# A change to a kernel

A Trainium2 kernel in raw Bass for eight cores. Each change is traced through the code before it is run; then its result is given, and at the end why.

## The inputs

From the reference program:

~~~python
D_MODEL = 1024
BATCH = 2
SEQ = 8192
DEPTH = 1
PLE_DIM = 256
N_HEADS = 4
NOPE_DIM = 128
ROPE_DIM = 64
V_DIM = 128
QK_DIM = NOPE_DIM + ROPE_DIM
Q_LORA = 256
KV_LORA = 128
ATTN_WIDTH = N_HEADS * V_DIM
CONV_WIDTH = D_MODEL - ATTN_WIDTH
CONV_K = 3
ROPE_THETA = 10000.0
RMS_EPS = 1e-6
Q_BLOCK = 128
NEG_INF = -1e30
IN_WIDTHS = (Q_LORA, KV_LORA, ROPE_DIM, ATTN_WIDTH,
             CONV_WIDTH, CONV_WIDTH, CONV_WIDTH, CONV_WIDTH)
IN_TOTAL = Q_LORA + KV_LORA + ROPE_DIM + ATTN_WIDTH + 4 * CONV_WIDTH
def setup_inputs(seed: int = 0) -> dict:
    key = jax.random.key(seed)
    ks = jax.random.split(key, 20)
    f32 = jnp.float32
    def nrm(k, shape, fan_in):
        return jax.random.normal(k, shape, f32) * (fan_in ** -0.5)
    def gain(k, n):
        return 1.0 + 0.02 * jax.random.normal(k, (DEPTH, n), f32)
    x = jax.random.normal(ks[0], (BATCH, SEQ, D_MODEL), f32)
    p = jax.random.normal(ks[1], (DEPTH, BATCH, SEQ, PLE_DIM), f32)
    positions = jnp.broadcast_to(jnp.arange(SEQ, dtype=jnp.int32)[None, :], (BATCH, SEQ))
    return {
        "x": x,
        "p": p,
        "positions": positions,
        "g_in": gain(ks[2], D_MODEL),
        "w_in": nrm(ks[3], (DEPTH, D_MODEL, IN_TOTAL), D_MODEL),
        "g_cq": gain(ks[4], Q_LORA),
        "w_uq": nrm(ks[5], (DEPTH, Q_LORA, N_HEADS * QK_DIM), Q_LORA),
        "g_ckv": gain(ks[6], KV_LORA),
        "w_ukv": nrm(ks[7], (DEPTH, KV_LORA, N_HEADS * (NOPE_DIM + V_DIM)), KV_LORA),
        "g_q": gain(ks[8], QK_DIM),
        "g_k": gain(ks[9], QK_DIM),
        "conv_w": nrm(ks[10], (DEPTH, CONV_K, CONV_WIDTH), CONV_K),
        "g_oa": gain(ks[11], ATTN_WIDTH),
        "g_oc": gain(ks[12], CONV_WIDTH),
        "w_o": nrm(ks[13], (DEPTH, D_MODEL, D_MODEL), D_MODEL),
        "w_pl": nrm(ks[14], (DEPTH, PLE_DIM, D_MODEL), PLE_DIM),
        "w_plg": nrm(ks[15], (DEPTH, D_MODEL, D_MODEL), D_MODEL),
        "g_pl": gain(ks[16], D_MODEL),
    }
~~~

## The kernel

This version passes the check below. Parts that the changes do not touch are left out, as marked.

~~~python
import math
import numpy as np
import concourse.bass as bass
import concourse.mybir as mybir
from concourse.bass_utils import run_bass_kernel_spmd
F32 = mybir.dt.float32
BF16 = mybir.dt.bfloat16
I32 = mybir.dt.int32
AF = mybir.ActivationFunctionType
ALU = mybir.AluOpType
AX = mybir.AxisListType
NEG = -30000.0
WARM = 8
EPS = 1e-6
NXT = 3
NPT = 6
NG = 16
NT = 64
NM = 4
TWO_PI = 2.0 * math.pi
SIN_SCALE = TWO_PI * (1.0 - 2e-6)
class Tally:
    def __init__(self, nc, table):
        self.nc, self.table = nc, table
        self.sems, self.total, self.marks = {}, {}, {}
    def _sem(self, name):
        if name not in self.sems:
            self.sems[name] = self.nc.alloc_semaphore(name)
            self.total[name] = 0
        return self.sems[name]
    def sig(self, name, *key, by=1):
        sem = self._sem(name)
        self.total[name] += by
        assert (name, key) not in self.marks, (name, key)
        self.marks[(name, key)] = self.total[name]
        return sem, by
    def dma(self, name, *key):
        return self.sig(name, *key, by=16)
    def on(self, name, *key):
        sem = self._sem(name)
        if self.table is None:
            return sem, 1
        return sem, self.table[(name, key)]
def weave(items, skew, live):
    todo, now, since, out = list(items), [], skew, []
    while todo or now:
        if todo and len(now) < live and since >= skew:
            now.append([todo.pop(0), 0])
            since = 0
        for a in list(now):
            name, n = a[0][:-1], a[0][-1]
            out.append((name, a[1]))
            a[1] += 1
            if a[1] == n:
                now.remove(a)
        since += 1
    return out
def bc(ap, axis, n):
    a = ap.unsqueeze(axis)
    shp = list(a.shape)
    shp[axis] = n
    return a.broadcast_to(shp)
def flat(ap):
    return ap.rearrange("p a b -> p (a b)")
def kv_round(r):
    items = []
    if r < NG:
        items.append(("front", r, 8))
    if 0 <= r - 1 < NG:
        items.append(("a", r - 1, 12))
    if 0 <= r - 2 < NG:
        items.append(("b", r - 2, 14))
    return weave(items, 0, 3)
def jobs_in_round(r):
    return [(k, st) for k, st in kv_round(r) if (k[0] == "a" and st == 11) or (k[0] == "b" and st == 13)]
class Plan:
    pass
def build_once(table):
    nc = bass.Bass("TRN2", target_bir_lowering=False)
    T = Tally(nc, table)
    sig, on, dma = T.sig, T.on, T.dma
    D = {}
    def din(name, shape, dt=F32):
        D[name] = nc.dram_tensor(name, list(shape), dt, kind="ExternalInput").ap()
    din("x_kv", [8192, 1024])
    din("x_own", [16, 128, 1024])
    din("x_halo", [32, 1024])
# ... lines 88 to 107 left out
    out = nc.dram_tensor("out_own", [16, 128, 1024], F32, kind="ExternalOutput").ap()
# ... lines 109 to 111 left out
    def A(name, shape, dt):
        nb = size[dt]
        for d in shape[1:]:
            nb *= d
        off = pos[0]
        pos[0] += (nb + 63) // 64 * 64
        assert pos[0] <= nc.sbuf_top, (name, pos[0])
        return nc.alloc_sbuf_tensor_at(name, list(shape), dt, offset=off)
    bk = [nc.alloc_psum_tensor("bk%d" % i, [128, 512], F32) for i in range(8)]
    def bkb(i):
        return bk[i][:].bitcast(BF16)
    w_own = A("w_own", [128, 8, 2816], BF16)
    w_kv = A("w_kv", [128, 8, 192], BF16)
    w_uq = A("w_uq", [128, 2, 768], BF16)
    w_uk = A("w_uk", [128, 4, 128], BF16)
# ... lines 127 to 132 left out
    idf = A("idf", [128, 128], F32)
    idb = A("idb", [128, 128], BF16)
    maskb = A("maskb", [128, 8, 128], BF16)
    invf = A("invf", [128, 32], F32)
    g_in_pp = A("s_g_in_pp", [128, 8], F32)
# ... lines 138 to 141 left out
    gq_pp = A("gq_pp", [128, 1], F32)
    gk_pp = A("gk_pp", [128, 1], F32)
    gqk_pp = A("gqk_pp", [128, 1], F32)
    g_ckv_b = A("g_ckv_b", [128, 128], F32)
    g_kr_b = A("g_kr_b", [128, 64], F32)
    g_qr_b = A("g_qr_b", [128, 64], F32)
    epsb = A("epsb", [128, 1], F32)
    b192 = A("b192", [128, 1], F32)
    zerob = A("zerob", [128, 1], F32)
    ones_bf = A("ones_bf", [128, 128], BF16)
    ones_f = A("ones_f", [128, 1], F32)
    cosQ = A("cosQ", [128, 16, 32], F32)
    sinQ = A("sinQ", [128, 16, 32], F32)
    xThalo = A("xThalo", [128, 8, 16, 2], BF16)
    QpT = A("QpT", [128, 4, 512], BF16)
    QrT = A("QrT", [128, 2, 4, 512], BF16)
    sza = A("sza", [128, 4, 512], BF16)
    ycT = A("ycT", [128, 4, 512], BF16)
    poso_i = A("poso_i", [128, 16], I32)
    region = pos[0]
    xt = [A("xt%d" % i, [128, 1024], F32) for i in range(NXT)]
    cosK = A("cosK", [128, 64, 32], F32)
    sinK = A("sinK", [128, 64, 32], F32)
    wsts = [A("wst", [128, 1504], F32), A("wst_b", [128, 1504], F32)]
    over = pos[0]
    masks_f = A("masks_f", [128, 8, 128], F32)
    posk_i = A("posk_i", [128, 64], I32)
    xh_f = A("xh_f", [32, 1024], F32)
    posf = A("posf", [128, 64], F32)
    ang = A("ang", [128, 64, 32], F32)
    tu = [A("tu0", [128, 2048], F32), A("tu1", [128, 2048], F32)]
    tn = [A("tn0", [128, 2048], I32)] * 2
    hj = A("hj", [32, 1024], BF16)
    hs = A("hs", [32, 1], F32)
    hb = A("hb", [32, 1024], BF16)
    pos[0] = over
    xb = [A("xb0", [128, 1024], BF16), A("xb1", [128, 1024], BF16)]
    sqj = A("sqj", [128, 1024], BF16)
    xTg = [A("xTg0", [128, 8, 512], BF16), A("xTg1", [128, 8, 512], BF16)]
    ssqx = [A("ssqx0", [128, 4], F32), A("ssqx1", [128, 4], F32)]
    rstdx = [A("rstdx0", [128, 4], F32), A("rstdx1", [128, 4], F32)]
    csts = [A("cst0", [128, 4, 192], F32), A("cst1", [128, 4, 192], F32)]
    scr = A("scr", [128, 768], F32)
    sqk = A("sqk", [128, 4, 512], BF16)
    ssqc = A("ssqc", [128, 4], F32)
    ssqps = [A("ssqp0", [128, 4], F32), A("ssqp1", [128, 4], F32)]
    rstdc = A("rstdc", [128, 4], F32)
    vtmp = A("vtmp", [128, 4, 128], F32)
    ssqkn = A("ssqkn", [128, 4, 4], F32)
    krg = A("krg", [128, 4, 64], F32)
    ra = A("ra", [128, 4, 64], F32)
    rb = A("rb", [128, 4, 64], F32)
    krd = A("krd", [128, 4, 128], BF16)
    pos[0] = region
    w_o = A("s_w_o", [128, 8, 1024], BF16)
    w_plg = A("s_w_plg", [128, 8, 1024], BF16)
    w_pl = A("s_w_pl", [128, 2, 1024], BF16)
# ... lines 199 to 268 left out
        jobs.append((D["w_uq"][c * 128:(c + 1) * 128, :], 768, [(w_uq[:, c, :], 0, 768)], g_cq_pp[:, c:c + 1]))
    NJ = len(jobs)
    epi_jobs = [(D["w_o"], w_o, c, g_o_pp) for c in range(8)] + [(D["w_plg"], w_plg, c, g_pl_pp) for c in range(8)]
    epi_jobs += [(D["w_pl"], w_pl, c, None) for c in range(2)]
    NE = len(epi_jobs)
    def epi_job_engine(k):
        return "act" if epi_jobs[k][3] is not None and k % 2 else "dve"
    def key_blocks(m):
        return 16 * m + 16
    def c0_of(m, kb):
        r = kb - 16 * m
        return 0 if r < 0 else (r // 4) * 128
    def it_of(m, h, kb):
        return h * key_blocks(m) + kb
    L1_ORDER = weave([("l1", s, 6) for s in range(4)], 1, 2)
    CZ_ORDER = weave([("cq", 0, 10)] + [("za", s, 3) for s in range(4)], 2, 3)
    Q_ORDER = weave([("q", s, 10) for s in range(4)], 4, 2)
    CONV_ORDER = weave([("cv", j, 12) for j in range(4)], 5, 2)
    EPI_ORDER = weave([("ep", s, 18) for s in range(4)], 8, 2)
    def sync_program(sp):
        def ld_x(t):
            if t >= NXT:
                sp.wait_ge(*on("sqx", t - NXT))
                sp.wait_ge(*on("xb", t - NXT))
            sp.dma_start(out=xt[t % NXT][:], in_=D["x_kv"][t * 128:(t + 1) * 128, :]).then_inc(*dma("xin%d" % (t % NXT), t))
        def ld_job(k):
            if k >= NJ:
                return
            if k >= 2:
                sp.wait_ge(*on("wjob", k - 2))
            elif k == 0:
                sp.wait_ge(*on("Aabs"))
            src, n = jobs[k][0], jobs[k][1]
            sp.dma_start(out=wsts[k % 2][:, 0:n], in_=src).then_inc(*dma("wst%d" % (k % 2), k))
        for t in range(NXT):
            ld_x(t)
        for dst, src in ((idf, D["ident"]), (invf, D["inv_freq"].partition_broadcast(128)), (posk_i, D["pos_kv"]),
                         (poso_i, D["pos_own"]), (g_in_pp, D["g_in_pp"]), (g_pl_pp, D["g_pl_pp"]),
                         (g_o_pp, D["g_o_pp"]), (g_cq_pp, D["g_cq_pp"]), (cw, D["conv_wT"]),
                         (gq_pp, D["g_q"][0:128].rearrange("(p o) -> p o", o=1)),
                         (gk_pp, D["g_k"][0:128].rearrange("(p o) -> p o", o=1)),
                         (g_ckv_b, D["g_ckv"].partition_broadcast(128)),
                         (g_kr_b, D["g_k"][128:192].partition_broadcast(128)),
                         (g_qr_b, D["g_q"][128:192].partition_broadcast(128))):
            sp.dma_start(out=dst[:], in_=src).then_inc(*dma("const", dst.name))
        sp.dma_start(out=masks_f[:], in_=D["masks"]).then_inc(*dma("late", "masks"))
        sp.dma_start(out=xh_f[:], in_=D["x_halo"]).then_inc(*dma("late", "halo"))
        for hf in range(2):
            if hf:
                sp.wait_ge(*on("w_kv", hf - 1))
            sp.dma_start(out=wsts[0][:, 0:768].rearrange("p (c n) -> p c n", c=4),
                         in_=D["w_in"][hf * 512:(hf + 1) * 512, 256:448].rearrange("(c p) n -> p c n", p=128)
                         ).then_inc(*dma("wst0", "kv", hf))
        sp.wait_ge(*on("w_kv", 1))
        sp.dma_start(out=wsts[0][:, 0:1024], in_=D["w_ukv"]).then_inc(*dma("wst0", "ukv"))
        ld_job(0)
        ld_job(1)
        ld_x(NXT)
        nj = 0
        for r in range(NG + 2):
            for (kind, G), st in kv_round(r):
                if kind == "front" and st % 2 == 0 and 4 * G + st // 2 + 1 < NT:
                    t = 4 * G + st // 2 + 1
                    if t + NXT < NT:
                        ld_x(t + NXT)
                elif (kind == "a" and st == 11) or (kind == "b" and st == 13):
                    ld_job(nj + 2)
                    nj += 1
        for m in range(NM):
            for (_, s), st in L1_ORDER:
                if st == 0:
                    t = 4 * m + s
                    if m == 0 and s == 0:
                        sp.wait_ge(*on("KrT", NG - 1))
                        sp.wait_ge(*on("krd", NG - 1))
                    if m > 0 and s < 2:
                        sp.wait_ge(*on("fin", 4 * m - 1, 1))
                    if s >= 2:
                        sp.wait_ge(*on("sqo", t - 2))
                        sp.wait_ge(*on("xob", t - 2))
                    sp.dma_start(out=xos[s % 2][:], in_=D["x_own"][t]).then_inc(*dma("xo%d" % (s % 2), t))
            if m == 0:
                sp.wait_ge(*on("ycT", 0, 3))
                for k in range(NE):
                    if k >= 4:
                        sp.wait_ge(*on("epi_" + epi_job_engine(k - 4), k - 4))
                    src, _, c, _ = epi_jobs[k]
                    sp.dma_start(out=wst2[k % 4][:], in_=src[c * 128:(c + 1) * 128, :]).then_inc(
                        *dma("w2_%d" % (k % 4), k))
            for (_, s), st in EPI_ORDER:
                t = 4 * m + s
                if st == 0:
# ... lines 361 to 363 left out
                    if s >= 2:
                        sp.wait_ge(*on("x1", t - 2, 1))
                        sp.wait_ge(*on("pb16", t - 2))
                    sp.dma_start(out=xrs[s % 2][:], in_=D["x_own"][t]).then_inc(*dma("xr%d" % (s % 2), t))
                    sp.dma_start(out=pfs[s % 2][:], in_=D["p_own"][t]).then_inc(*dma("p%d" % (s % 2), t))
                elif st == 17:
                    sp.wait_ge(*on("fin", t, 1))
                    sp.dma_start(out=out[t], in_=outst[t % 2][:]).then_inc(*dma("out%d" % (t % 2), t))
        sp.wait_ge(*on("out0", 14))
        sp.wait_ge(*on("out1", 15))
    def tensor_program(pe):
        pe.wait_ge(*on("idb"))
        pe.wait_ge(*on("hb"))
        for c in range(8):
            ins = pe.transpose(out=bkb(0).rearrange("p (c t) -> p c t", c=8)[:, c, 0:32],
                               in_=hb[:, c * 128:(c + 1) * 128], identity=idb[0:32, 0:32])
        ins.then_inc(*sig("htr"))
        pe.wait_ge(*on("wst0", "ukv"))
        wukv = wsts[0][:, 0:1024].rearrange("p (h n) -> p h n", h=4)
        for h in range(4):
            ins = pe.transpose(out=bk[1][:, h * 128:(h + 1) * 128], in_=wukv[:, h, 0:128], identity=idf[:])
        ins.then_inc(*sig("uktr"))
        def front(G, st):
            if st % 2:
                t = 4 * G + st // 2
                pe.wait_ge(*on("xb", t))
                if t >= 2:
                    pe.wait_ge(*on("xTg", t - 2))
                elif t == 0:
                    pe.wait_ge(*on("xThalo"))
                else:
                    pe.wait_ge(*on("Aabs"))
                dst = bkb(t % 2).rearrange("p (c t) -> p c t", c=8)
                for c in range(8):
                    ins = pe.transpose(out=dst[:, c, :], in_=xb[t % 2][:, c * 128:(c + 1) * 128], identity=idb[:])
                ins.then_inc(*sig("xtr", t))
        def back_a(G, st):
            if st < 2:
                for tq in (2 * st, 2 * st + 1):
                    pe.wait_ge(*on("xTg", 4 * G + tq))
                    if G == 0:
                        pe.wait_ge(*on("w_kv", 1))
                    elif tq % 2 == 0:
                        pe.wait_ge(*on("cst", G - 1, tq + 1))
                    pcv = bk[2 + tq // 2][:, (tq % 2) * 192:(tq % 2) * 192 + 192]
                    for c in range(8):
                        ins = pe.matmul(pcv, lhsT=xTg[G % 2][:, c, tq * 128:(tq + 1) * 128], rhs=w_kv[:, c, :],
                                        start=c == 0, stop=c == 7)
                    ins.then_inc(*sig("cvmm", G, tq))
            elif st == 10:
                pe.wait_ge(*on("Vp", G))
                if G:
                    pe.wait_ge(*on("KcT", G - 1))
                dst = bkb(6).rearrange("p (c t) -> p c t", c=8)
                for tq in range(4):
                    ins = pe.transpose(out=dst[:, tq, :], in_=Vp[:, 4 * G + tq, :], identity=idb[:])
                ins.then_inc(*sig("vtr", G))
        def back_b(G, st):
# ... lines 422 to 432 left out
            elif st == 12:
                pe.wait_ge(*on("krd", G))
                if G:
                    pe.wait_ge(*on("KrT", G - 1))
                dst = bkb(7).rearrange("p (c t) -> p c t", c=8)
                for tq in range(4):
                    ins = pe.transpose(out=dst[:, tq, :], in_=krd[:, tq, :], identity=idb[:])
                ins.then_inc(*sig("ktr", G))
        for r in range(NG + 2):
            for (kind, G), st in kv_round(r):
                if kind == "front":
                    front(G, st)
                elif kind == "a":
                    back_a(G, st)
                else:
                    back_b(G, st)
        def warm(bank):
            for _ in range(WARM):
                pe.matmul(bk[bank][:, :], lhsT=idb[:], rhs=w_o[:, 0, 0:512], start=True, stop=True)
        for m in range(NM):
            for (_, s), st in L1_ORDER:
                if st == 4:
# ... lines 455 to 460 left out
                    else:
                        pe.wait_ge(*on("xTg", NT - 2 + s))
                    dst = bkb(s % 2).rearrange("p (c t) -> p c t", c=8)
                    for c in range(8):
                        ins = pe.transpose(out=dst[:, c, :], in_=xobs[s % 2][:, c * 128:(c + 1) * 128],
                                           identity=idb[:])
                    ins.then_inc(*sig("xotr", t))
            for (kind, s), st in CZ_ORDER:
# ... lines 469 to 483 left out
                elif kind == "cq" and st == 8:
                    pe.wait_ge(*on("cqn", m))
                    if m == 0:
                        pe.wait_ge(*on("sqk", NT - 1))
                    else:
                        pe.wait_ge(*on("sgm", 4 * m - 1, 1))
                    dst = bkb(4).rearrange("p (c s t) -> p c s t", c=2, s=4)
                    for q in range(4):
                        for c2 in range(2):
                            ins = pe.transpose(out=dst[:, c2, q, :], in_=cqn[:, q, c2 * 128:(c2 + 1) * 128],
                                               identity=idb[:])
                    ins.then_inc(*sig("cqtr", m))
                elif kind == "za" and st == 0:
# ... lines 497 to 499 left out
                    elif m == 0:
                        pe.wait_ge(*on("sqk", NT - 1))
                        pe.wait_ge(*on("KcT", NG - 1))
                    else:
# ... lines 504 to 508 left out
            for (_, s), st in Q_ORDER:
# ... lines 510 to 523 left out
                elif st == 8:
# ... lines 525 to 529 left out
                    elif s == 1:
                        pe.wait_ge(*on("sza", m, 2))
                    dst = bkb(4 + par).rearrange("p (c t) -> p c t", c=8)
                    for h in range(4):
                        pe.transpose(out=dst[:, h, :], in_=qnbs[par][:, h, :], identity=idb[:])
                    for h in range(4):
                        ins = pe.transpose(out=dst[:, 4 + h, :], in_=qrbs[par][:, h, :], identity=idb[:])
                    ins.then_inc(*sig("qtr", t))
            for h in range(4):
# ... lines 539 to 547 left out
            CB, CC, CX, ZC = 768, 1280, 1792, 2304
# ... lines 549 to 592 left out
            def scores(h, kb):
# ... lines 594 to 610 left out
                if r >= 0:
                    ins = pe.matmul(ps[:, c0:c0 + 128], lhsT=idb[:], rhs=maskb[:, (c0 // 128 % 2) * 4 + r % 4, :],
                                    start=False, stop=True)
                ins.then_inc(*sig("s", m, it))
            def rowsums(h):
                pe.wait_ge(*on("racc", m, it_of(m, h, nk - 1)))
                for q in range(4):
                    ins = pe.matmul(bk[6][:, q * 4 + h:q * 4 + h + 1], lhsT=racc[h % 2][:, q * 128:(q + 1) * 128],
                                    rhs=ones_f[:], start=True, stop=True)
                ins.then_inc(*sig("rsmm", m, h))
# ... lines 621 to 636 left out
            for (_, s), st in EPI_ORDER:
# ... lines 638 to 648 left out
                elif st == 5:
                    pe.wait_ge(*on("yb", t))
                    if s:
                        pe.wait_ge(*on("yaT", t - 1))
                    dst = bkb(7).rearrange("p (c t) -> p c t", c=8)
                    for c in range(4):
                        ins = pe.transpose(out=dst[:, c, :], in_=yb[:, c * 128:(c + 1) * 128], identity=idb[:])
                    ins.then_inc(*sig("ytr", t))
                elif st in (6, 7):
# ... lines 658 to 675 left out
                elif st == 10:
                    pe.wait_ge(*on("x1b", t))
                    if s:
                        pe.wait_ge(*on("x1T", t - 1))
                    dst = bkb(2).rearrange("p (c t) -> p c t", c=8)
                    for c in range(8):
                        ins = pe.transpose(out=dst[:, c, :], in_=x1b[:, c * 128:(c + 1) * 128], identity=idb[:])
                    ins.then_inc(*sig("x1tr", t))
                elif st == 11:
# ... lines 685 to 687 left out
                    else:
                        pe.wait_ge(*on("OTb", m, 3))
                    dst = bkb(5).rearrange("p (c t) -> p c t", c=8)
                    for c in range(2):
                        ins = pe.transpose(out=dst[:, 4 + c, :], in_=pb16[:, c * 128:(c + 1) * 128], identity=idb[:])
                    ins.then_inc(*sig("ptr", t))
                elif st in (12, 14):
# ... lines 695 to 709 left out
                        pe.wait_ge(*on("gmul", t, 0))
                    for c in range(2):
                        ins = pe.matmul(bk[5][:, :], lhsT=pTt[:, c, :], rhs=w_pl[:, c, n * 512:(n + 1) * 512],
                                        start=c == 0, stop=c == 1)
                    ins.then_inc(*sig("plmm", t, n))
    def scalar_program(act):
        act.wait_ge(*on("zerob"))
        for k in range(2):
            act.wait_ge(*on("tab", "k", k))
            tab = (sinK, cosK)[k]
            act.activation(out=flat(tab[:]), in_=tu[k][:], func=AF.Sin, scale=SIN_SCALE, bias=zerob[:]).then_inc(
                *sig("ropeK", k))
        act.wait_ge(*on("late", "halo"))
        act.activation(out=hj[:], in_=xh_f[:], func=AF.Square, accum_out=hs[:]).then_inc(*sig("hs", 0))
        act.wait_ge(*on("hs", 0))
        act.activation(out=hs[:], in_=hs[:], func=AF.Ln, scale=1.0 / 1024, bias=epsb[0:32]).then_inc(*sig("hs", 1))
        act.wait_ge(*on("hs", 1))
        act.activation(out=hs[:], in_=hs[:], func=AF.Exp, scale=-0.5, bias=zerob[0:32]).then_inc(*sig("hs", 2))
        act.wait_ge(*on("xThalo"))
        def square_x(t):
            act.wait_ge(*on("xin%d" % (t % NXT), t))
            if t:
                act.wait_ge(*on("sqx", t - 1))
            act.activation(out=sqj[:], in_=xt[t % NXT][:], func=AF.Square,
                           accum_out=ssqx[t // 4 % 2][:, t % 4:t % 4 + 1]).then_inc(*sig("sqx", t))
        def back_a(G, st):
            gp = G % 2
            if st == 2:
                act.wait_ge(*on("sqx", 4 * G + 3))
                act.activation(out=rstdx[gp][:], in_=ssqx[gp][:], func=AF.Ln, scale=1.0 / 1024,
                               bias=epsb[:]).then_inc(*sig("lnx", G))
                act.wait_ge(*on("lnx", G))
                act.activation(out=rstdx[gp][:], in_=rstdx[gp][:], func=AF.Exp, scale=-0.5,
                               bias=zerob[:]).then_inc(*sig("rstdx", G))
            elif st in (3, 4):
                for tq in (2 * st - 6, 2 * st - 5):
                    act.wait_ge(*on("cvmm", G, tq | 1))
                    if tq == 0:
                        act.wait_ge(*on("rstdx", G))
                        if G >= 2:
                            act.wait_ge(*on("vtmp", G - 2))
                            act.wait_ge(*on("krg", G - 2))
                    pcv = bk[2 + tq // 2][:, (tq % 2) * 192:(tq % 2) * 192 + 192]
                    act.activation(out=csts[gp][:, tq, :], in_=pcv, func=AF.Copy,
                                   scale=rstdx[gp][:, tq:tq + 1]).then_inc(*sig("cst", G, tq))
            elif st == 7:
                act.wait_ge(*on("ssqc", G))
                if G:
                    act.wait_ge(*on("vtmp", G - 1))
                act.activation(out=rstdc[:], in_=ssqc[:], func=AF.Ln, scale=1.0 / 128, bias=epsb[:]).then_inc(
                    *sig("lnc", G))
                act.wait_ge(*on("lnc", G))
                act.activation(out=rstdc[:], in_=rstdc[:], func=AF.Exp, scale=-0.5, bias=zerob[:]).then_inc(
                    *sig("rstdc", G))
            elif st == 11:
                act.wait_ge(*on("vtr", G))
                act.copy(out=KcT[:, G * 512:(G + 1) * 512].rearrange("p (a b) -> p a b", a=4),
                         in_=bkb(6).rearrange("p (c t) -> p c t", c=8)[:, 0:4, :]).then_inc(*sig("KcT", G))
        def back_b(G, st):
            if st in (2, 4, 6, 8):
                tq = st // 2 - 1
                n = 4 * G + tq
                act.wait_ge(*on("knope", n))
                if tq == 0 and G:
                    act.wait_ge(*on("ssqk", G - 1))
                act.activation(out=sqk[:, tq, :], in_=bk[4 + tq % 2][:, :], func=AF.Square).then_inc(*sig("sqk", n))
            elif st == 11:
                act.wait_ge(*on("ssqkn", G))
                rk = rstdk[:, 4 * G:4 * G + 4, :]
                act.activation(out=rk, in_=ssqkn[:], func=AF.Ln, scale=1.0 / 192, bias=epsb[:]).then_inc(
                    *sig("lnk", G))
                act.wait_ge(*on("lnk", G))
                act.activation(out=rk, in_=rk, func=AF.Exp, scale=-0.5, bias=b192[:]).then_inc(*sig("rstdk", G))
            elif st == 13:
                act.wait_ge(*on("ktr", G))
                hp = 0 if G < 8 else 64
                col0 = (G % 8) * 512
                act.copy(out=KrT[hp:hp + 64, col0:col0 + 512].rearrange("p (a b) -> p a b", a=4),
                         in_=bkb(7).rearrange("p (c t) -> p c t", c=8)[hp:hp + 64, 0:4, :]).then_inc(*sig("KrT", G))
        square_x(0)
        for r in range(NG + 2):
            for (kind, G), st in kv_round(r):
                if kind == "front":
                    if st % 2 == 0 and 4 * G + st // 2 + 1 < NT:
                        square_x(4 * G + st // 2 + 1)
                elif kind == "a":
                    back_a(G, st)
                else:
                    back_b(G, st)
        act.wait_ge(*on("krd", NG - 1))
        act.wait_ge(*on("ssqkn", NG - 1))
        act.wait_ge(*on("wjob", NJ - 1))
        act.wait_ge(*on("ktr", NG - 1))
        def sigmoid(dst, src, name, *key):
            act.activation(out=dst, in_=src, func=AF.Exp, scale=-1.0, bias=zerob[:]).then_inc(*sig(name + "_e", *key))
            act.wait_ge(*on(name + "_e", *key))
            act.activation(out=dst, in_=dst, func=AF.Ln, scale=1.0, bias=ones_f[:]).then_inc(*sig(name + "_l", *key))
            act.wait_ge(*on(name + "_l", *key))
            act.activation(out=dst, in_=dst, func=AF.Exp, scale=-1.0, bias=zerob[:]).then_inc(*sig(name, *key))
        for m in range(NM):
            nk = key_blocks(m)
            for (_, s), st in L1_ORDER:
                t = 4 * m + s
                if st == 1:
# ... lines 814 to 816 left out
                    if s >= 2:
                        act.wait_ge(*on("xob", t - 2))
                    act.activation(out=sjs[s % 2][:], in_=xos[s % 2][:], func=AF.Square,
                                   accum_out=sos[s % 2][:]).then_inc(*sig("sqo", t))
                elif st == 2:
# ... lines 822 to 884 left out
            for (_, j), st in CONV_ORDER:
# ... lines 886 to 902 left out
                elif st == 11:
                    act.wait_ge(*on("gT", m, j))
                    act.activation(out=sqb4[:, j, :], in_=gT[:, j, :], func=AF.Square).then_inc(*sig("sqb4", m, j))
            act.wait_ge(*on("ycsum", m))
            act.activation(out=rbc[:], in_=bk[0][:, :], func=AF.Ln, scale=1.0 / 512, bias=epsb[:]).then_inc(
# ... lines 908 to 934 left out
            for (_, s), st in EPI_ORDER:
                t, par = 4 * m + s, s % 2
                if st == 3:
                    act.wait_ge(*on("o1", t))
                    if s >= 2:
                        act.wait_ge(*on("yb", t - 2))
                    act.activation(out=sjk[:, 0:512], in_=o1s[par][:], func=AF.Square,
                                   accum_out=sg1s[par][:]).then_inc(*sig("sg1", t, 0))
                    act.wait_ge(*on("sg1", t, 0))
# ... lines 944 to 954 left out
                elif st == 8:
                    act.wait_ge(*on("x1", t, 1))
                    act.activation(out=sjk[:], in_=x1s[par][:], func=AF.Square,
                                   accum_out=sg2s[par][:]).then_inc(*sig("sg2", t, 0))
                    act.wait_ge(*on("sg2", t, 0))
# ... lines 960 to 981 left out
    def vector_program(dve):
        def tt(out_, a, b, op):
            return dve.tensor_tensor(out=out_, in0=a, in1=b, op=op)
# ... lines 985 to 1009 left out
        dve.wait_ge(*on("late", "halo"))
        dve.wait_ge(*on("hs", 2))
        dve.tensor_scalar(out=hb[:], in0=xh_f[:], scalar1=hs[:], scalar2=None, op0=ALU.mult).then_inc(*sig("hb"))
        dve.wait_ge(*on("htr"))
        dve.tensor_copy(out=xThalo[:].rearrange("p c t h -> p c (t h)"),
                        in_=bkb(0).rearrange("p (c t) -> p c t", c=8)[:, :, 0:32]).then_inc(*sig("xThalo"))
        for hf in range(2):
            dve.wait_ge(*on("wst0", "kv", hf))
            tt(w_kv[:, hf * 4:(hf + 1) * 4, :], wsts[0][:, 0:768].rearrange("p (c n) -> p c n", c=4),
               bc(g_in_pp[:, hf * 4:(hf + 1) * 4], 2, 192), ALU.mult).then_inc(*sig("w_kv", hf))
        dve.wait_ge(*on("wst0", "ukv"))
        wukv = wsts[0][:, 0:1024].rearrange("p (h n) -> p h n", h=4)
        dve.tensor_copy(out=w_uk[:], in_=wukv[:, :, 0:128]).then_inc(*sig("w_uk"))
        dve.tensor_copy(out=w_uv[:], in_=wukv[:, :, 128:256]).then_inc(*sig("w_uv"))
        dve.wait_ge(*on("uktr"))
        dve.wait_ge(*on("gqk"))
        dve.tensor_scalar(out=Aabs[:].rearrange("p h n -> p (h n)"), in0=bk[1][:, :], scalar1=gqk_pp[:], scalar2=None,
                          op0=ALU.mult).then_inc(*sig("Aabs"))
        dve.wait_ge(*on("ropeK", 1))
        dve.wait_ge(*on("maskb"))
        def cast_x(t):
            dve.wait_ge(*on("xin%d" % (t % NXT), t))
            if t >= 2:
                dve.wait_ge(*on("xtr", t - 2))
            dve.tensor_copy(out=xb[t % 2][:], in_=xt[t % NXT][:]).then_inc(*sig("xb", t))
        def weight_job(k):
            if k >= NJ:
                return
            _, _, pieces, gain = jobs[k]
            dve.wait_ge(*on("wst%d" % (k % 2), k))
            for dst, lo, hi in pieces:
                ins = dve.tensor_scalar(out=dst, in0=wsts[k % 2][:, lo:hi], scalar1=gain, scalar2=None, op0=ALU.mult)
            ins.then_inc(*sig("wjob", k))
        def back_a(G, st):
            gp = G % 2
            cst = csts[gp]
            if st == 5:
                dve.wait_ge(*on("cst", G, 3))
                tt(scr[:], flat(cst[:]), flat(cst[:]), ALU.mult).then_inc(*sig("scr", G))
            elif st == 6:
                dve.wait_ge(*on("scr", G))
                if G:
                    dve.wait_ge(*on("lnc", G - 1))
                s3 = scr[:].rearrange("p (a b) -> p a b", a=4)
                dve.tensor_reduce(out=ssqps[gp][:], in_=s3[:, :, 128:192], axis=AX.X, op=ALU.add).then_inc(
                    *sig("ssqp", G))
                dve.tensor_reduce(out=ssqc[:], in_=s3[:, :, 0:128], axis=AX.X, op=ALU.add).then_inc(*sig("ssqc", G))
            elif st == 8:
                dve.wait_ge(*on("rstdc", G))
                tt(vtmp[:], cst[:, :, 0:128], bc(rstdc[:], 2, 128), ALU.mult).then_inc(*sig("vtmp", G))
            elif st == 9:
                dve.wait_ge(*on("vtmp", G))
                tt(Vp[:, 4 * G:4 * G + 4, :], vtmp[:], bc(g_ckv_b[:], 1, 4), ALU.mult).then_inc(*sig("Vp", G))
        def back_b(G, st):
            gp = G % 2
            if st == 9:
                dve.wait_ge(*on("sqk", 4 * G + 3))
                if G:
                    dve.wait_ge(*on("lnk", G - 1))
                dve.tensor_reduce(out=flat(ssqkn[:]), in_=sqk[:].rearrange("p a (h n) -> p (a h) n", h=4), axis=AX.X,
                                  op=ALU.add).then_inc(*sig("ssqk", G))
            elif st == 10:
                dve.wait_ge(*on("ssqk", G))
                tt(ssqkn[:], ssqkn[:], bc(ssqps[gp][:], 2, 4), ALU.add).then_inc(*sig("ssqkn", G))
        cast_x(0)
        nj = 0
        for r in range(NG + 2):
            for (kind, G), st in kv_round(r):
                if kind == "front" and st % 2 == 0:
                    if 4 * G + st // 2 + 1 < NT:
                        cast_x(4 * G + st // 2 + 1)
                elif kind == "front":
                    t = 4 * G + st // 2
                    dve.wait_ge(*on("xtr", t))
                    if G >= 2:
                        dve.wait_ge(*on("cvmm", G - 2, 3))
                    dve.tensor_copy(out=xTg[G % 2][:, :, (t % 4) * 128:(t % 4 + 1) * 128],
                                    in_=bkb(t % 2).rearrange("p (c t) -> p c t", c=8)).then_inc(*sig("xTg", t))
                elif kind == "a":
                    back_a(G, st)
                else:
                    back_b(G, st)
                if (kind == "a" and st == 11) or (kind == "b" and st == 13):
                    weight_job(nj)
                    nj += 1
        assert nj >= NJ
        dve.wait_ge(*on("krd", NG - 1))
        dve.wait_ge(*on("ktr", NG - 1))
        dve.wait_ge(*on("KrT", NG - 1))
        for m in range(NM):
            nk = key_blocks(m)
            for (_, s), st in L1_ORDER:
# ... lines 1102 to 1283 left out
                elif st == 11:
                    dve.wait_ge(*on("ptr", t))
                    if s:
                        dve.wait_ge(*on("plmm", t - 1, 1))
                    dve.tensor_copy(out=pTt[:], in_=bkb(5).rearrange("p (c t) -> p c t", c=8)[:, 4:6, :]).then_inc(
                        *sig("pTt", t))
                elif st in (14, 16):
                    n = st // 2 - 7
                    sl = slice(n * 512, (n + 1) * 512)
                    gt = gt_[:, sl]
                    dve.wait_ge(*on("plmm", t, n))
                    dve.wait_ge(*on("sgm", t, n))
                    tt(gt, bk[5][:, :], gt, ALU.mult).then_inc(*sig("gmul", t, n))
                    dve.wait_ge(*on("gmul", t, n))
                    if n == 0 and t >= 2:
                        dve.wait_ge(*on("out%d" % (t % 2), t - 2))
                    tt(outst[t % 2][:, sl], gt, x1[:, sl], ALU.add).then_inc(*sig("fin", t, n))
    def gpsimd_program(pool):
        def tt(out_, a, b, op):
            return pool.tensor_tensor(out=out_, in0=a, in1=b, op=op)
        pool.memset(epsb[:], EPS)
        pool.memset(b192[:], -0.5 * math.log(192.0))
        pool.memset(zerob[:], 0.0)
        pool.memset(ones_bf[:], 1.0)
        pool.memset(ones_f[:], 1.0)
        pool.memset(QrT[:], 0.0).then_inc(*sig("zerob"))
        pool.wait_ge(*on("const", g_qr_b.name))
        pool.tensor_copy(out=idb[:], in_=idf[:]).then_inc(*sig("idb"))
        pool.wait_ge(*on("late", "halo"))
        pool.tensor_copy(out=maskb[:], in_=masks_f[:]).then_inc(*sig("maskb"))
        pool.wait_ge(*on("ropeK", 1))
        pool.wait_ge(*on("hb"))
        for r in range(NG + 2):
            for (kind, G), st in kv_round(r):
                if kind != "b":
                    continue
                cst = csts[G % 2]
                cK = cosK[:, 4 * G:4 * G + 4, :]
                sK = sinK[:, 4 * G:4 * G + 4, :]
                if st == 0:
                    pool.wait_ge(*on("cst", G, 3))
                    tt(krg[:], cst[:, :, 128:192], bc(g_kr_b[:], 1, 4), ALU.mult).then_inc(*sig("krg", G))
                    pool.wait_ge(*on("krg", G))
                    tt(ra[:, :, 0:32], krg[:, :, 0:32], cK, ALU.mult)
                    tt(ra[:, :, 32:64], krg[:, :, 32:64], cK, ALU.mult)
                elif st == 1:
                    tt(rb[:, :, 0:32], krg[:, :, 32:64], sK, ALU.mult)
                    tt(rb[:, :, 32:64], krg[:, :, 0:32], sK, ALU.mult).then_inc(*sig("krb", G))
                elif st == 3:
                    pool.wait_ge(*on("krb", G))
                    if G:
                        pool.wait_ge(*on("ktr", G - 1))
                    tt(krd[:, :, 0:32], ra[:, :, 0:32], rb[:, :, 0:32], ALU.subtract)
                    tt(krd[:, :, 32:64], ra[:, :, 32:64], rb[:, :, 32:64], ALU.add).then_inc(*sig("krh", G))
                elif st == 5:
                    pool.wait_ge(*on("krh", G))
                    pool.tensor_copy(out=krd[:, :, 64:128], in_=krd[:, :, 0:64]).then_inc(*sig("krd", G))
        for m in range(NM):
            if m == 0:
                pool.wait_ge(*on("KrT", NG - 1))
                pool.wait_ge(*on("wjob", NJ - 1))
                pool.wait_ge(*on("ssqkn", NG - 1))
                pool.wait_ge(*on("xThalo"))
            else:
                pool.wait_ge(*on("fin", 4 * m - 1, 1))
            pool.tensor_copy(out=xTh[:, :, :, 0:2], in_=xThalo[:, :, 4 * m:4 * m + 4, :]).then_inc(*sig("halo", m))
    with nc.Block() as block:
        @block.tensor
        def _(pe):
            tensor_program(pe)
        @block.scalar
        def _(act):
            scalar_program(act)
        @block.vector
        def _(dve):
            vector_program(dve)
        @block.gpsimd
        def _(pool):
            gpsimd_program(pool)
        @block.sync
        def _(sp):
            sync_program(sp)
    return nc, T
def build_program():
    table = build_once(None)[1].marks
    return build_once(table)[0]
_CACHE = {}
def _get_program():
    if "nc" not in _CACHE:
        _CACHE["nc"] = build_program()
    return _CACHE["nc"]
def _host_inputs(x, p, positions, g_in, w_in, g_cq, w_uq, g_ckv, w_ukv, g_q, g_k, conv_w, g_oa, g_oc, w_o, w_pl,
# ... lines 1376 to 1396 left out
    for core in range(8):
# ... lines 1398 to 1406 left out
        def mk(r, target):
            return zero if r < target else (tri if r == target else full)
        masks = np.stack([mk(r, j) for r in range(4)] + [mk(r, 3 - j) for r in range(4)], axis=1)
        d = dict(shared)
        d.update(
            x_kv=x[b],
            x_own=f(xb_[blocks]),
            x_halo=f(halo.reshape(32, 1024)),
# ... lines 1415 to 1421 left out
def kernel(**inputs):
    in_maps, blocks_all = _host_inputs(**inputs)
    nc = _get_program()
    res = run_bass_kernel_spmd(nc, in_maps, core_ids=list(range(8)))
    out = np.empty((2, 64, 128, 1024), np.float32)
    for core in range(8):
        o = np.asarray(res.results[core]["out_own"]).reshape(16, 128, 1024)
        out[core // 4, blocks_all[core]] = o
    return out.reshape(2, 8192, 1024)
~~~

## The check

Each version is built for the chip and then run in the instruction-level simulator with its race detector on. The run must end, and the outputs must be finite and agree with the reference within bounds. A version can fail by a data race, a semaphore race, a deadlock, NaN or inf, wrong values, a read of memory that it has not written, or a refusal by the build. The simulator fills memory that was never written with NaN and refuses most reads of bytes that still belong to an earlier tile.

## Change 1, to the kernel above

~~~diff
--- before.py
+++ after.py
@@ -12,7 +12,7 @@
 NEG = -30000.0
 WARM = 8
 EPS = 1e-6
-NXT = 3
+NXB = 6
 NPT = 6
 NG = 16
 NT = 64
@@ -159,7 +159,7 @@
     ycT = A("ycT", [128, 4, 512], BF16)
     poso_i = A("poso_i", [128, 16], I32)
     region = pos[0]
-    xt = [A("xt%d" % i, [128, 1024], F32) for i in range(NXT)]
+    xb = [A("xb%d" % i, [128, 1024], BF16) for i in range(NXB)]
     cosK = A("cosK", [128, 64, 32], F32)
     sinK = A("sinK", [128, 64, 32], F32)
     wsts = [A("wst", [128, 1504], F32), A("wst_b", [128, 1504], F32)]
@@ -175,7 +175,6 @@
     hs = A("hs", [32, 1], F32)
     hb = A("hb", [32, 1024], BF16)
     pos[0] = over
-    xb = [A("xb0", [128, 1024], BF16), A("xb1", [128, 1024], BF16)]
     sqj = A("sqj", [128, 1024], BF16)
     xTg = [A("xTg0", [128, 8, 512], BF16), A("xTg1", [128, 8, 512], BF16)]
     ssqx = [A("ssqx0", [128, 4], F32), A("ssqx1", [128, 4], F32)]
@@ -286,11 +285,6 @@
     CONV_ORDER = weave([("cv", j, 12) for j in range(4)], 5, 2)
     EPI_ORDER = weave([("ep", s, 18) for s in range(4)], 8, 2)
     def sync_program(sp):
-        def ld_x(t):
-            if t >= NXT:
-                sp.wait_ge(*on("sqx", t - NXT))
-                sp.wait_ge(*on("xb", t - NXT))
-            sp.dma_start(out=xt[t % NXT][:], in_=D["x_kv"][t * 128:(t + 1) * 128, :]).then_inc(*dma("xin%d" % (t % NXT), t))
         def ld_job(k):
             if k >= NJ:
                 return
@@ -300,8 +294,6 @@
                 sp.wait_ge(*on("Aabs"))
             src, n = jobs[k][0], jobs[k][1]
             sp.dma_start(out=wsts[k % 2][:, 0:n], in_=src).then_inc(*dma("wst%d" % (k % 2), k))
-        for t in range(NXT):
-            ld_x(t)
         for dst, src in ((idf, D["ident"]), (invf, D["inv_freq"].partition_broadcast(128)), (posk_i, D["pos_kv"]),
                          (poso_i, D["pos_own"]), (g_in_pp, D["g_in_pp"]), (g_pl_pp, D["g_pl_pp"]),
                          (g_o_pp, D["g_o_pp"]), (g_cq_pp, D["g_cq_pp"]), (cw, D["conv_wT"]),
@@ -323,15 +315,10 @@
         sp.dma_start(out=wsts[0][:, 0:1024], in_=D["w_ukv"]).then_inc(*dma("wst0", "ukv"))
         ld_job(0)
         ld_job(1)
-        ld_x(NXT)
         nj = 0
         for r in range(NG + 2):
             for (kind, G), st in kv_round(r):
-                if kind == "front" and st % 2 == 0 and 4 * G + st // 2 + 1 < NT:
-                    t = 4 * G + st // 2 + 1
-                    if t + NXT < NT:
-                        ld_x(t + NXT)
-                elif (kind == "a" and st == 11) or (kind == "b" and st == 13):
+                if (kind == "a" and st == 11) or (kind == "b" and st == 13):
                     ld_job(nj + 2)
                     nj += 1
         for m in range(NM):
@@ -386,7 +373,7 @@
         def front(G, st):
             if st % 2:
                 t = 4 * G + st // 2
-                pe.wait_ge(*on("xb", t))
+                pe.wait_ge(*on("xin%d" % (t % NXB), t))
                 if t >= 2:
                     pe.wait_ge(*on("xTg", t - 2))
                 elif t == 0:
@@ -395,7 +382,7 @@
                     pe.wait_ge(*on("Aabs"))
                 dst = bkb(t % 2).rearrange("p (c t) -> p c t", c=8)
                 for c in range(8):
-                    ins = pe.transpose(out=dst[:, c, :], in_=xb[t % 2][:, c * 128:(c + 1) * 128], identity=idb[:])
+                    ins = pe.transpose(out=dst[:, c, :], in_=xb[t % NXB][:, c * 128:(c + 1) * 128], identity=idb[:])
                 ins.then_inc(*sig("xtr", t))
         def back_a(G, st):
             if st < 2:
@@ -727,10 +714,10 @@
         act.activation(out=hs[:], in_=hs[:], func=AF.Exp, scale=-0.5, bias=zerob[0:32]).then_inc(*sig("hs", 2))
         act.wait_ge(*on("xThalo"))
         def square_x(t):
-            act.wait_ge(*on("xin%d" % (t % NXT), t))
+            act.wait_ge(*on("xin%d" % (t % NXB), t))
             if t:
                 act.wait_ge(*on("sqx", t - 1))
-            act.activation(out=sqj[:], in_=xt[t % NXT][:], func=AF.Square,
+            act.activation(out=sqj[:], in_=xb[t % NXB][:], func=AF.Square,
                            accum_out=ssqx[t // 4 % 2][:, t % 4:t % 4 + 1]).then_inc(*sig("sqx", t))
         def back_a(G, st):
             gp = G % 2
@@ -1027,11 +1014,6 @@
                           op0=ALU.mult).then_inc(*sig("Aabs"))
         dve.wait_ge(*on("ropeK", 1))
         dve.wait_ge(*on("maskb"))
-        def cast_x(t):
-            dve.wait_ge(*on("xin%d" % (t % NXT), t))
-            if t >= 2:
-                dve.wait_ge(*on("xtr", t - 2))
-            dve.tensor_copy(out=xb[t % 2][:], in_=xt[t % NXT][:]).then_inc(*sig("xb", t))
         def weight_job(k):
             if k >= NJ:
                 return
@@ -1071,14 +1053,12 @@
             elif st == 10:
                 dve.wait_ge(*on("ssqk", G))
                 tt(ssqkn[:], ssqkn[:], bc(ssqps[gp][:], 2, 4), ALU.add).then_inc(*sig("ssqkn", G))
-        cast_x(0)
         nj = 0
         for r in range(NG + 2):
             for (kind, G), st in kv_round(r):
-                if kind == "front" and st % 2 == 0:
-                    if 4 * G + st // 2 + 1 < NT:
-                        cast_x(4 * G + st // 2 + 1)
-                elif kind == "front":
+                if kind == "front":
+                    if st % 2 == 0:
+                        continue
                     t = 4 * G + st // 2
                     dve.wait_ge(*on("xtr", t))
                     if G >= 2:
@@ -1301,6 +1281,14 @@
     def gpsimd_program(pool):
         def tt(out_, a, b, op):
             return pool.tensor_tensor(out=out_, in0=a, in1=b, op=op)
+        def ld_x(t):
+            if t >= NXB:
+                pool.wait_ge(*on("sqx", t - NXB))
+                pool.wait_ge(*on("xtr", t - NXB))
+            pool.dma_start(out=xb[t % NXB][:], in_=D["x_kv"][t * 128:(t + 1) * 128, :]).then_inc(
+                *dma("xin%d" % (t % NXB), t))
+        for t in range(NXB):
+            ld_x(t)
         pool.memset(epsb[:], EPS)
         pool.memset(b192[:], -0.5 * math.log(192.0))
         pool.memset(zerob[:], 0.0)
@@ -1315,6 +1303,10 @@
         pool.wait_ge(*on("hb"))
         for r in range(NG + 2):
             for (kind, G), st in kv_round(r):
+                if kind == "front" and st % 2 and 4 * G + st // 2 - 1 >= 0:
+                    t = 4 * G + st // 2 - 1 + NXB
+                    if t < NT:
+                        ld_x(t)
                 if kind != "b":
                     continue
                 cst = csts[G % 2]
~~~

### Trace

1. Hunks, in order.
- `NXT = 3` becomes `NXB = 6`.
- Six BF16 `xb` tiles replace the three F32 `xt` tiles at `region`.
- The two `xb` tiles after `pos[0] = over` go, so `sqj` and all tiles after it in that overlay move down.
- SP loses `ld_x`, its three early calls, `ld_x(NXT)` and the loop calls.
- PE `front` waits on `xin` and reads `xb[t % NXB]`.
- ACT `square_x` reads the BF16 tile.
- DVE loses `cast_x`; its front branch keeps only odd stages.
- Pool gains `ld_x`, six calls at its start, and one call at odd front stages.

2. Space and offsets at `region`. Old: 3 x 4096 = 12288 bytes per partition. New: 6 x 2048 = 12288. `cosK`, `sinK`, `wsts` and `over` keep their addresses, and the later overlay shrinks by 4096. No space failure.

3. Legality of the load. `x_kv` is F32 and `xb` is BF16, so the DMA casts. The Trainium skill's DMA page says that a cast during DMA is SWDGE only, issued from GpSimd. `pool.dma_start` meets that. The PE transpose takes BF16 `xb` with BF16 `idb` into the BF16 view of a bank, as before. ACT may read BF16. This closes.

4. Load ring. Slots at the start: t=0..5 go to `xb0`..`xb5`, with `xin0`..`xin5` each at 16.
- In round 0, st=1 gives index -1 and is skipped. st=3 gives t=6 in slot 0, waiting for `sqx` 0 and `xtr` 0; st=5 gives t=7; st=7 gives t=8.
- In round 1, st=1 gives 4+0-1+6 = 9. In round 8, st=1 gives 32-1+6 = 37, waiting on tile 31.
- The last load is t=63, from index 57 (G=14, st=5). Indices 58 to 62 give t of 64 or more and are skipped. Every tile 0..63 is loaded once.

Both readers of a slot, ACT's square and PE's transposes, are waited for before the overwrite. Each `xin` semaphore has one DMA in flight, since the next issue waits on consumers that passed the previous value. No semaphore race.

5. Could Pool's new waits deadlock? At front stage st, Pool waits for the transpose of tile 4G+st//2-1, one tile behind. That tile was loaded about six tiles earlier. PE issues it at an odd front stage and needs `xin` and, from t=2, `xTg` of t-2, which DVE produces at its own front stages. PE's first need for Pool's `krd` is at b stage 12, after all eight front stages of that round; with skew 0 every item advances one stage per pass. DVE's `cvmm` wait for G-2 belongs to an earlier round. ACT's next square needs a tile already issued. At the start, the six loads have no waits and `zerob`, `idb` and `maskb` follow them. The graph has no cycle in the printed lines; `back_b` on PE is partly unseen.

6. PE lost its wait on DVE's `xb`. Did that wait also protect banks? Bank 0 at t=0 waits for `xThalo`, which follows DVE's read of bank 0. Bank 1 at t=1 waits for `Aabs`, which follows DVE's read of bank 1. From t=2, `xTg` of t-2 frees the bank. The identity comes from `idb`, already waited for at PE's start. This closes.

7. The moved overlay, byte offsets from `over`.
- First users: `masks_f` 0..4096, `posk_i` ..4352, `xh_f` ..8448, `posf` ..8704, `ang` ..16896, `tu0` ..25088, `tu1` ..33280, `tn0` ..41472, then `hj`, `hs`, `hb`.
- Second users before: `xb0`/`xb1` 0..4096, `sqj` 4096..6144.
- Second users now: `sqj` 0..2048, `xTg0` 2048..10240, `xTg1` ..18432, the four `ssqx`/`rstdx` ..18688, `cst` ..24832, `scr` ..27904, `sqk` ..32000.

Formerly the first writer over `masks_f` was DVE's `cast_x(0)`, which follows `dve.wait_ge(*on("maskb"))`. Now it is ACT's `square_x(0)`, writing `sqj`.

8. Question: is ACT's first write of `sqj` ordered after Pool's `pool.tensor_copy(out=maskb[:], in_=masks_f[:])`, which reads bytes 0..4096?
- ACT's waits before it are `zerob`, `tab` 0 and 1, `late` halo, `hs` 0 to 2, `xThalo` and `xin0`.
- `zerob` is signalled by Pool before that copy. The Pool load behind `xin0` is issued before it too.
- `late` orders the mask DMA's write, not Pool's read.
- `xThalo` is DVE's, after `htr`. PE's `htr` follows `idb` and `hb`; Pool signals `idb` before the copy.
- DVE's `hb` follows `late` and `hs`. DVE's printed wait on `maskb` comes after `Aabs`, later than `xThalo`.

`square_x(0)` sits immediately after `act.wait_ge(*on("xThalo"))`, with no other wait except `xin0`. The hidden DVE lines 985 to 1009 precede `xThalo`, but the printed wait on `maskb` suggests none there. Nothing printed orders the read before the write. Before the change, `sqj` lay over `posk_i` and `xh_f`, where `xThalo` follows DVE's read of `xh_f` for `hb`; that guard fitted the old address only.

9. How likely is an actual overlap? Both sides start from `late`: Pool needs one copy of 1024 elements, while ACT goes through three activations, DVE, PE and DVE again. The copy probably ends first, so values may well be right, but no semaphore states it. The engines synchronise only through semaphores, by the Trainium skill's architecture page, so this remains an unordered read and write of the same SBUF bytes.

10. Other moved tiles. `xTg` is written by DVE after its `maskb` and `ropeK` waits. `ssqx0` at 18432 lies over `tu0`, as its old address did; ACT's own Sin reads come before the activation that signals `hs` 0, for which ACT waits before `square_x(0)`, and `ropeK` 1 is waited for by DVE and Pool. `cst` and `sqk` are written by ACT much later, behind `cvmm`, `xTg` and DVE's waits. `krg` to `krd` (34368..38464) lie on `tn0`, used early, and Pool waits for `ropeK` 1 and `hb`. No further fault shows.

11. Weighing. The ring, the cast and the waits around `xb` hold. The one fault is the shift of `sqj` onto `masks_f` without a wait for `maskb` on ACT, met at `square_x(0)`. A race detector that works by ordering should report Pool's read against ACT's write. The remaining chance of passing rests on unseen DVE lines or on detection only of real overlap.

Verdict before the run: it fails with a data race (chance of passing: 8 in 100).

### Result

The version failed with a data race.

~~~text
RaceCondition: Single-core race (core 0)
WRITE(sqj_102) without proper synchronization with prior op READ(masks_f_91) which is Pool instruction #18, but this WRITE is only synchronized with Pool instructions through #17.
Prior Instruction I-16784 :  PL TensorCopy out=[dt.bfloat16@maskb_55_set:[[1024, 128], [1, 1024]]] in=[dt.float32@masks_f_91_set:[[1024, 128], [1, 1024]]]  update:S[maskb]++1
Current Instruction I-8375 : ACT Activation out=[dt.bfloat16@sqj_102_set:[[1024, 128], [1, 1024]], dt.float32@ssqx0_105_set:[[4, 128], [1, 1]]] in=[dt.bfloat16@xb0_81_set:[[1024, 128], [1, 1024]], 0, 1, 0] func=ActivationFunctionType.Square  update:S[sqx]++1
~~~

## Trying a fix

Step 8 found this: Pool instruction #18 is the `maskb` copy reading `masks_f_91`, and ACT, ordered only through #17, writes `sqj_102` over it. The moved overlay set it off. ACT needs Pool's `maskb` signal before `square_x(0)`.

~~~diff
--- before.py
+++ after.py
@@ -714,4 +714,5 @@
         act.activation(out=hs[:], in_=hs[:], func=AF.Exp, scale=-0.5, bias=zerob[0:32]).then_inc(*sig("hs", 2))
         act.wait_ge(*on("xThalo"))
+        act.wait_ge(*on("maskb"))
         def square_x(t):
             act.wait_ge(*on("xin%d" % (t % NXB), t))
~~~

The wait orders every ACT write of `sqj` after Pool's copy. Pool reaches `maskb` without needing any ACT result: the first six loads wait for nothing, and `const` and `late` come from SP. No cycle and no new count or byte arises. DVE already waits for `maskb` before `xTg0`, which covers the rest of `masks_f`. What remains is a second fault hidden in left-out lines, or trouble with the casting loads. Chance of passing: 84 in 100.

The patched version passed the check.

The run confirms that one ACT wait on `maskb` removes the reported race and that no second fault stood behind it in the check; the patched version was not run on a chip. The patch cures the fault. The wait sits once, before the loop, so it gives up only the overlap of the first square with Pool's mask copy and keeps the casting loads whole.

## Why change 1 failed

The deciding rule is that a write must be ordered after every earlier read of the same bytes on another engine. The Trainium skill's architecture page says that engines synchronise only through semaphores and that unsynced access to the same memory is a real hazard. A chip could therefore get damaged masks if Pool's copy is late (not run). Before the change, the first writer there was DVE's `cast_x(0)`, behind `dve.wait_ge(*on("maskb"))`.

The trace in hindsight. Step 8 decided it. One detail there is false: "`hs` 0 to 2" as ACT's waits. ACT waits for `hs` 0 and 1 only; it signals `hs` 2, and DVE waits for that. The conclusion stands. The offsets in step 7 and the loads in step 4 recount correctly. Step 8 rested partly on hidden DVE lines, with "suggests none there"; the message settles that they gave no ordering for this pair. Step 11's doubt about detection without actual overlap is settled too, since the message objects to missing synchronization. Step 9's "probably ends first" remains a guess, not run. The patched version's pass agrees with steps 4 to 6 on the loads, the absence of a deadlock and the bank waits.

To carry over. When deleting tiles from an overlay moves later ones, recompute the byte ranges and check that each engine's first write to a moved tile is ordered, by that engine's own wait or explicit drain or through a chain of other waits, after every earlier read and write of the bytes now under it. A removed writer may have held that wait for its own engine only.
